# A change to a kernel

A Trainium2 kernel in Tile for eight cores. Each change is traced through the code before it is run; then its result is given, and at the end why.

## The inputs

From the reference program:

~~~python
D_MODEL = 2048
BATCH = 1
SEQ = 512
DEPTH = 2
GRID_W = 64
CTX_LEN = 256
HEAD_DIM = 128
Q_BLOCK = 128
ROPE_BASE = 10000.0
EPS = 1e-6
NEG_INF = -1e30
A_HEADS = 8
A_QK_DIM = 64
A_V_DIM = 128
B_HEADS = 8
B_KV_HEADS = 2
WINDOW = 128
NBAND = (WINDOW + Q_BLOCK - 1) // Q_BLOCK
PAD = NBAND * Q_BLOCK
BAND = (2 * NBAND + 1) * Q_BLOCK
C_HEADS = 8
C_KV_HEADS = 2
D_HEADS = 8
D_Q_RANK = 512
D_KV_RANK = 256
D_NOPE = 128
D_ROPE = 64
D_V = 128
A_Q = A_HEADS * 2 * A_QK_DIM
A_K = A_HEADS * 2 * A_QK_DIM
A_V = A_HEADS * A_V_DIM
A_IN = A_Q + A_K + A_V
B_Q = B_HEADS * HEAD_DIM
B_K = B_KV_HEADS * HEAD_DIM
B_V = B_KV_HEADS * HEAD_DIM
B_IN = B_Q + B_K + B_V
C_Q = C_HEADS * HEAD_DIM
C_K = C_KV_HEADS * HEAD_DIM
C_V = C_KV_HEADS * HEAD_DIM
C_IN = C_Q + C_K + C_V
D_IN = D_Q_RANK + D_KV_RANK + D_ROPE
MIX_WIDTH = A_HEADS * A_V_DIM + B_HEADS * HEAD_DIM
EVEN_IN = A_IN + B_IN + MIX_WIDTH
ODD_IN = C_IN + D_IN + MIX_WIDTH
N_EVEN = (DEPTH + 1) // 2
N_ODD = DEPTH // 2
def setup_float32(seed: int = 0) -> dict:
    key = jax.random.key(0)
    ks = jax.random.split(key, 23)
    n = lambda k, shape, s: jax.random.normal(k, shape, jnp.float32) * s
    gain = lambda k, shape: 1.0 + 0.02 * jax.random.normal(k, shape, jnp.float32)
    return {
        "x": n(ks[0], (BATCH, SEQ, D_MODEL), 1.0),
        "c": n(ks[1], (BATCH, D_MODEL), 1.0),
        "ctx": n(ks[2], (BATCH, CTX_LEN, D_MODEL), 1.0),
        "c_ctx": n(ks[3], (D_MODEL,), 1.0),
        "w_mod": n(ks[4], (DEPTH, D_MODEL, 3 * D_MODEL), 0.5 * D_MODEL ** -0.5),
        "b_mod": n(ks[5], (DEPTH, 3 * D_MODEL), 0.01),
        "norm_g": gain(ks[6], (DEPTH, D_MODEL)),
        "w_o": n(ks[7], (DEPTH, MIX_WIDTH, D_MODEL), MIX_WIDTH ** -0.5),
        "final_g": gain(ks[8], (D_MODEL,)),
        "e_w_in": n(ks[9], (N_EVEN, D_MODEL, EVEN_IN), D_MODEL ** -0.5),
        "a_lam_q1": n(ks[10], (N_EVEN, A_QK_DIM), 0.1),
        "a_lam_k1": n(ks[11], (N_EVEN, A_QK_DIM), 0.1),
        "a_lam_q2": n(ks[12], (N_EVEN, A_QK_DIM), 0.1),
        "a_lam_k2": n(ks[13], (N_EVEN, A_QK_DIM), 0.1),
        "a_sub_g": gain(ks[14], (N_EVEN, A_V_DIM)),
        "b_sink": n(ks[15], (N_EVEN, B_HEADS), 1.0),
        "o_w_in": n(ks[16], (N_ODD, D_MODEL, ODD_IN), D_MODEL ** -0.5),
        "c_q_g": gain(ks[17], (N_ODD, HEAD_DIM)),
        "c_k_g": gain(ks[18], (N_ODD, HEAD_DIM)),
        "d_q_a_g": gain(ks[19], (N_ODD, D_Q_RANK)),
        "d_kv_a_g": gain(ks[20], (N_ODD, D_KV_RANK)),
        "d_w_q_b": n(ks[21], (N_ODD, D_Q_RANK, D_HEADS * (D_NOPE + D_ROPE)), D_Q_RANK ** -0.5),
        "d_w_kv_b": n(ks[22], (N_ODD, D_KV_RANK, D_HEADS * (D_NOPE + D_V)), D_KV_RANK ** -0.5),
    }
def setup_float32(seed=0):
    import zlib
    import numpy as np
    out = dict(_drawn_inputs(seed))
    spreads = {}
    factors = {'b_mod': 8.0,
     'norm_g': 8.0,
     'final_g': 23.87,
     'a_lam_q1': 8.0,
     'a_lam_k1': 3.508,
     'a_lam_q2': 200.0,
     'a_lam_k2': 3.92,
     'a_sub_g': 8.0,
     'b_sink': 8.0,
     'c_q_g': 8.0,
     'c_k_g': 8.0,
     'd_q_a_g': 8.0,
     'd_kv_a_g': 8.0,
     'd_w_q_b': 5.155}
    for name, (base, spread) in spreads.items():
        noise = np.random.default_rng([zlib.crc32(name.encode()), seed]).standard_normal(out[name].shape)
        drawn = base * np.exp(spread * noise) if base else spread * noise
        out[name] = __import__('jax').numpy.asarray(drawn.astype(out[name].dtype))
    for name, factor in factors.items():
        out[name] = (out[name] * factor).astype(out[name].dtype)
    return out
def setup_inputs():
    return {k: jnp.asarray(v).astype(jnp.bfloat16) for k, v in setup_float32(0).items()}
~~~

## The kernel

This version passes the check below. Parts that the changes do not touch are left out, as marked.

~~~python
import math
import ml_dtypes
import numpy as np
import concourse.tile as tile
from concourse import bass, mybir
F32 = mybir.dt.float32
BF = mybir.dt.bfloat16
HF = mybir.dt.float16
ACT = mybir.ActivationFunctionType
ALU = mybir.AluOpType
AX = mybir.AxisListType
EPS = 1e-6
GROUPS = [list(range(8))]
# ... lines 14 to 23 left out
def _bc(a, d, n):
    shape = list(a.shape)
# ... lines 26 to 56 left out
def kernel(tc, ins, outs):
# ... lines 58 to 60 left out
    pdve = nc.vector.partition_id()
# ... lines 62 to 66 left out
    ident_d = nc.inline_tensor(np.eye(128, dtype=np.float32).astype(bf), "ident")
# ... lines 68 to 77 left out
    with ExitStack() as es:
        cp = es.enter_context(tc.sbuf_pool(name="const", bufs=1))
        wp = es.enter_context(tc.sbuf_pool(name="weights", bufs=1))
# ... lines 81 to 86 left out
        po = es.enter_context(tc.psum_pool(name="po", bufs=1))
        region = [tc.manual_schedule()]
        region[0].__enter__()
        manual = {"PE", "DVE"}
# ... lines 91 to 98 left out
        def pj():
            return ppj.tile([128, 1024], F32, name="pj")
        def tps(dt=HF):
            return ptp.tile([128, 1024], dt, name="tps")
        def ops():
            return po.tile([128, 512], F32, name="ops")
        loads = []
        wait_load = mybir.DependencyInfo(mybir.DependencyClass.Sync, mybir.DependencyReason.DATA)
        def kslices(dst, src):
            return nc.sync.dma_start(out=dst, in_=src.rearrange("(k p) n -> p k n", p=128))
        def paced(dst, src):
            nk, n = dst.shape[1], dst.shape[2]
            step = nk if nk * n <= 1024 else max(2, 2048 // n)
            for k in range(0, nk, step):
                e = min(nk, k + step)
                i = kslices(dst[:, k:e, :], src[128 * k:128 * e, :])
                if len(loads) > 1:
# ... lines 116 to 146 stand in the diff
        identb = cp.tile([128, 128], BF, name="identb")
        nc.scalar.dma_start(out=identb[:], in_=ident_d[:])
        vrow = ap.tile([100, 128], BF, name="kvs")
        nc.scalar.dma_start(out=vrow[0:96, :], in_=ins["b_mod"][:].rearrange("l (t p) -> (l t) p", p=128))
        nc.scalar.dma_start(out=vrow[96:100, :], in_=ins["norm_g"][:].rearrange("l (t p) -> (l t) p", p=128))
        def load_wm(name, parts):
            t = wp.tile([128, 16, len(parts), 256], BF, name=name)
            for i, (l, sec) in enumerate(parts):
                nc.sync.dma_start(
                    out=t[:, :, i, :],
                    in_=ins["w_mod"][l][:, bass.ds(psp * 256 + 2048 * sec, 256)].rearrange("(p k) n -> p k n", k=16))
            return t
        xnat = ap.tile([128, 6, 256], BF, name="xnat")
        nc.sync.dma_start(out=xnat[:, 0:4, :], in_=ins["x"][0].rearrange("(t p) n -> p t n", p=128))
        nc.sync.dma_start(out=xnat[:, 4:6, :], in_=ins["ctx"][0].rearrange("(t p) n -> p t n", p=128))
        wmA = [load_wm("t1", [(0, 0)]), load_wm("t6", [(0, 1)])]
        w0 = ins["e_w_in"][0]
        W0a = wp.tile([128, 16, 4, 128], BF, name="t4")
        def load_a(s):
            kslices(W0a[:, :, s, :], w0[:, bass.ds(psp * 128 + 1024 * s, 128)])
        load_a(2)
        load_a(0)
        ident = cp.tile([128, 128], HF, name="ident")
        nc.vector.tensor_copy(ident[:], identb[:])
# ... lines 171 to 178 left out
        def rsqrt(dst, src):
            n = src.shape[1]
            nc.gpsimd.tensor_tensor(out=dst, in0=src, in1=mhalf[0:src.shape[0], 0:n], op=ALU.pow)
        def block(outs_, n, stream=None):
            return tc.collective(replica_groups=GROUPS, shared_outs=outs_, sems=n, stream=stream)
        def bcast(cc, i, dst, src, pat="R p f -> S p R f"):
            inc = cc.remote_dma_broadcast_einops(dst, src, remote_sem=cc.sems[i], repeat=pat)
            cc.wait_inc(cc.sems[i], inc, acquire=[dst])
        def allgather(dst, src, stream=None):
            with block([dst], 1, stream) as cc:
                bcast(cc, 0, dst, src)
# ... lines 190 to 199 left out
        def load_vT():
            t_ = tps(BF)
            nc.tensor.transpose(t_[:, 0:100], vrow[:], identb[0:100, 0:100])
            nc.vector.tensor_copy(vT[:], t_[:, 0:100])
            nc.vector.tensor_copy(bm[:], vT[:, 0:96].rearrange("p (a j) -> p a j", j=16)[:, :, bass.ds(pdve * 2, 2)])
# ... lines 205 to 220 left out
        for t in range(2):
            t_ = tps(BF)
            for j in range(6):
                nc.tensor.transpose(t_[:, 128 * j:128 * j + 128], xnat[:, j, 128 * t:128 * t + 128], identb[:])
            nc.vector.tensor_copy(xT[:, t, :], t_[:, 0:768])
            nc.scalar.activation(sq[:, t, :], t_[:, 0:768], ACT.Square, scale=0.0625)
        def stats_send(cc, i, got, n):
# ... lines 228 to 233 left out
            nc.scalar.copy(row[:, 0:n], ps[0:1, 0:n])
# ... lines 235 to 250 left out
        def rstd_bcast(got):
# ... lines 252 to 255 left out
            ps = pj()
            for j in range(6):
                nc.tensor.matmul(ps[:, 128 * j:128 * j + 128], lhsT=onesf[:], rhs=dg[:, j, :], start=True, stop=True)
            nc.scalar.copy(rb[:], ps[:, 0:768])
            rbo = tp.tile([98, 96], F32, name="rbo", bufs=1)
            nc.gpsimd.memset(rbo[96:98, :], 1.0)
            nc.vector.tensor_copy(rbo[0:96, 0:64], rb[0:96, bass.ds(pdve * 64, 64)])
            nc.vector.tensor_copy(rbo[0:96, 64:96], rb[0:96, bass.ds(pdve * 32 + 512, 32)])
# ... lines 264 to 281 left out
        hlo = wp.tile([128, 2, 8, 770], HF, name="lo")
# ... lines 283 to 299 left out
        HI = [hgs[0][:], hgs[1][:]]
# ... lines 301 to 304 left out
        nc.sync.dma_start(out=townt[:], in_=own_d[bass.ds(psp * 96, 96), :])
        nc.sync.dma_start(out=oc[:], in_=oc_d[:])
        lamv = cp.tile([128, 4, 64], BF, name="lamv")
        for i, nm in enumerate(["a_lam_q1", "a_lam_k1", "a_lam_q2", "a_lam_k2"]):
            nc.sync.dma_start(out=lamv[:, i, :], in_=_bc(ins[nm][0:1, :], 0, 128))
        sinkb = cp.tile([128, 1], BF, name="sinkb")
        nc.sync.dma_start(out=sinkb[:], in_=_bc(ins["b_sink"][0:1, bass.ds(psp, 1)], 0, 128))
        subg = cp.tile([128, 1], BF, name="subg")
        nc.sync.dma_start(out=subg[:], in_=ins["a_sub_g"][0].rearrange("(p o) -> p o", o=1))
        mask = cp.tile([128, 256], BF, name="mask")
        nc.sync.dma_start(out=mask[:], in_=mask_d[:])
        tabT = cp.tile([128, 4, 512], F32, name="tabT")
        nc.sync.dma_start(out=tabT[0:1, 0, 0:8].bitcast(HF)[:, 0:8], in_=hgs[1][0:1, 0, 0:8])
        load_a(1)
        nc.sync.dma_start(out=tabT[:], in_=full_d[:].rearrange("p (t n) -> p t n", t=4))
        later = [(0, 2), (1, 2), (1, 0), (1, 1)]
        wml = [load_wm("t1", [later[0]])]
        W0g = wp.tile([128, 16, 2, 128], BF, name="t6")
        for s in range(2):
            kslices(W0g[:, :, s, :], w0[:, bass.ds(psp * 128 + 4608 + 1024 * s, 128)])
        wml.append(load_wm("t1", [later[1]]))
# ... lines 326 to 335 stand in the diff
            tb = tp.tile([128, 256], F32, name="ropeb", bufs=1)
            va = ta[0:p, 0:g * 2 * h].rearrange("p (g t f) -> p g t f", g=g, t=2)
            vb = tb[0:p, 0:g * 2 * h].rearrange("p (g t f) -> p g t f", g=g, t=2)
            nc.vector.tensor_tensor(out=va, in0=src,
                                    in1=_bc(_bc(cos.unsqueeze(1).unsqueeze(1), 1, g), 2, 2), op=ALU.mult)
            sb = _bc(sin.unsqueeze(1), 1, g)
            nc.vector.scalar_tensor_tensor(out=vb[:, :, 0, :], in0=src[:, :, 1, :], scalar=-1.0, in1=sb,
                                           op0=ALU.mult, op1=ALU.mult)
            nc.vector.tensor_tensor(out=vb[:, :, 1, :], in0=src[:, :, 0, :], in1=sb, op=ALU.mult)
            nc.gpsimd.tensor_tensor(out=dst, in0=va, in1=vb, op=ALU.add)
# ... lines 346 to 349 left out
        def ropeT(dst, src, ps, kind, p=128, scale=1.0):
# ... lines 351 to 354 left out
            nc.vector.scalar_tensor_tensor(out=qs[0:p, :], in0=ps[0:p, :], scalar=scale, in1=tabT[0:p, 2 * kind + 1, :],
                                           op0=ALU.mult, op1=ALU.mult)
            nc.gpsimd.tensor_tensor(out=dst, in0=qc[0:p, :], in1=qs[0:p, :], op=ALU.add)
        def project(s, parts, W, n):
            last = len(parts) - 1
            for i, h in enumerate(parts):
                for R in range(8):
                    a, z, k = (i == 0 and R == 0), (i == last and R == 7), 2 * R + i % 2
                    nc.tensor.matmul(s[:, 0:512], lhsT=W(k), rhs=h[:, R, 0:512], start=a, stop=z)
                    if n > 512:
# ... lines 365 to 371 stand in the diff
            u = tp.tile([128, 768], F32, name="u")
            nc.vector.tensor_tensor(out=u[:, 0:n], in0=s[:, 0:n], in1=rb[:, 0:n], op=ALU.mult)
            nc.scalar.activation(u[:, 0:512], u[:, 0:512], ACT.Identity, bias=bcols[:, 0:1])
            if n > 512:
                nc.vector.tensor_scalar(u[:, 512:n], u[:, 512:n], bcols[:, 1:2], None, op0=ALU.add)
            return u
        fill = Filler()
        qkT = ap.tile([128, 3, 2, 768], HF, name="qkT")
        vA = ap.tile([128, 6, 128], HF, name="vA")
        gT = ap.tile([128, 2, 768], HF, name="gT")
        SB = 128 ** -0.5
        def gen_v():
            s = scores()
            yield from project(s, HI, lambda k: W0a[:, k, 2, :], 768)
            u = denorm(s, 768)
            raw = tp.tile([128, 768], HF, name="raw", bufs=1)
            nc.scalar.copy(raw[:], u[:])
            def post():
                t_ = tps()
# ... lines 391 to 397 stand in the diff
            u = denorm(s, 768)
            def post():
                ropeT(u[:, 0:512], u[:, 0:512], rope_mm(u[:, 0:512], kind), kind, scale=scale)
# ... lines 401 to 407 stand in the diff
            u = denorm(s, n)
            th = tp.tile([128, 768], HF, name="gth", bufs=1)
            nc.scalar.activation(th[:, 0:n], u[:, 0:n], ACT.Tanh, scale=0.5)
            nc.vector.scalar_tensor_tensor(out=gT[:, h, 0:n], in0=th[:, 0:n], scalar=1.0, in1=u[:, 0:n],
                                           op0=ALU.add, op1=ALU.mult)
        after = mybir.DependencyInfo(mybir.DependencyClass.NoSync, mybir.DependencyReason.DATA)
        def hold(i, prev, engine):
            if prev is not None and engine not in manual:
                tc.add_manual_dep(i.ins, prev.ins.name, after, reason="order")
        def own_slices(parts, name, prev=None):
            o = ap.tile([128, 2, 8, 98], HF, name=name)
            for t in range(2):
                for d, w, src in ((0, 64, bass.ds(pdve * 64, 64)), (64, 32, bass.ds(pdve * 32 + 512, 32)),
                                  (96, 2, slice(768, 770))):
                    i = nc.vector.tensor_copy(o[:, t, :, d:d + w], parts[t][:, :, src])
                    hold(i, prev, "DVE")
            return o
        kvg_t = []
        def gen_mod(i):
            l, sec = later[i]
# ... lines 428 to 439 stand in the diff
            s = pj()
            for i, h in enumerate((hi, lo)):
                for t in range(2):
                    for R in range(8):
# ... lines 444 to 456 stand in the diff
                ps = ops()
                nc.tensor.matmul(ps[0:96, :], lhsT=lh2[:], rhs=ssb[0:98, :], start=True, stop=True)
                kf = tp.tile([96, 256], F32, name="ckn", bufs=1)
                rope(kf[:].rearrange("p (g t f) -> p g t f", g=2, t=2),
                     ps[0:96, 0:256].rearrange("p (g t f) -> p g t f", g=2, t=2),
                     townt[:, 64:128], townt[:, 128:192], 2, 64)
                kvn = tp.tile([96, 768], HF, name="nat", bufs=1)
                nc.scalar.copy(kvn[:, 512:768], ps[0:96, 256:512])
                nc.scalar.copy(kvn[:, 0:256], kf[:])
                nc.vector.tensor_tensor(out=kvn[:, 256:512], in0=kf[:], in1=kvn[:, 0:256], op=ALU.subtract)
                def post2():
                    t_ = tps()
                    for j in range(6):
                        nc.tensor.transpose(t_[:, 96 * j:96 * j + 96], kvn[:, 128 * j:128 * j + 128], ident[0:96, 0:96])
                    kvs = ap.tile([128, 576], HF, name="kvs")
                    nc.scalar.copy(kvs[:], t_[:, 0:576])
# ... lines 473 to 480 stand in the diff
            nc.vector.tensor_reduce(out=nm[:], in_=s_view, axis=AX.X if len(s_view.shape) == 2 else AX.XY,
                                    op=ALU.max, negate=True)
            if sinkcol is not None:
                nc.vector.tensor_scalar(nm[:], nm[:], sinkcol[:, 1:2], None, op0=ALU.min)
            if not isinstance(scale, float):
                nc.vector.tensor_scalar(nm[:], nm[:], scale, None, op0=ALU.mult)
            P = tp.tile([128, 768], HF, name="P", bufs=3)
            sm = sp.tile([128, 1], F32, name="sm")
            pv = P[:, 0:n]
            if len(s_view.shape) == 3:
# ... lines 491 to 496 left out
            return P, sm
        flip = [0]
        def evac(dst, src):
            flip[0] ^= 1
            if flip[0]:
                nc.vector.tensor_copy(dst, src)
            else:
                nc.scalar.copy(dst, src)
# ... lines 505 to 531 left out
        def p_transposes(P, n, kp, t_=None):
            nk = n // kp
            t_ = t_ or tps()
            PT = tp.tile([128, 1024], HF, name="PT")
            for j0, j1 in ((0, 4), (4, nk)):
                if j0 < j1:
                    for j in range(j0, j1):
                        nc.tensor.transpose(t_[0:kp, 128 * j:128 * j + 128], P[:, kp * j:kp * j + kp], ident[:])
                    evac(PT[0:kp, 128 * j0:128 * j1], t_[0:kp, 128 * j0:128 * j1])
            return PT, nk
        def A_values(ti, PT, nk):
            kt0 = 0 if ti < 4 else 4
            o = ops()
            for j in range(nk):
                nc.tensor.matmul(o[:, 0:128], lhsT=PT[:, 128 * j:128 * j + 128], rhs=vA[:, kt0 + j, :],
                                 start=(j == 0), stop=(j == nk - 1))
# ... lines 548 to 553 left out
            rsqrt(rs[:], e[:])
            y = tp.tile([128, 128], HF, name="y")
            nc.vector.tensor_scalar(y[:], o[:, 0:128], rs[:], None, op0=ALU.mult)
            return y
        def A_out(ti, y):
            t2 = tps()
            nc.tensor.transpose(t2[:, 0:128], y[:], ident[:])
            return put_y(ti, 0, t2[:, 0:128], sg[:])
        v_last = [None]
        def v_out(o, PT, nk, kp, vparts):
            for j in range(nk):
# ... lines 565 to 577 stand in the diff
            nc.vector.tensor_tensor(out=lamp[:, i, :], in0=lamv[:, 2 * i, :], in1=lamv[:, 2 * i + 1, :], op=ALU.mult)
        nc.vector.reduce_sum(out=lams[:], in_=lamp[:], axis=AX.X)
        lame = cp.tile([128, 2], F32, name="lame")
        nc.scalar.activation(lame[:], lams[:], ACT.Exp)
        nlam = cp.tile([128, 1], F32, name="nlam")
        nc.vector.tensor_tensor(out=nlam[:], in0=lame[:, 1:2], in1=lame[:, 0:1], op=ALU.subtract)
        nc.vector.tensor_scalar(nlam[:], nlam[:], -0.2, None, op0=ALU.add)
        sink = cp.tile([128, 2], F32, name="sink")
        nc.vector.tensor_copy(sink[:, 0:1], sinkb[:])
        nc.vector.tensor_scalar(sink[:, 1:2], sinkb[:], -1.0, None, op0=ALU.mult)
        kap = cp.tile([128, 4], F32, name="kap")
        nc.vector.tensor_scalar(kap[:, 0:1], nlam[:], -1.0, nlam[:], op0=ALU.mult, op1=ALU.max)
        nc.vector.tensor_scalar(kap[:, 0:1], kap[:, 0:1], 1.0, None, op0=ALU.add)
        nc.vector.reciprocal(kap[:, 1:2], kap[:, 0:1])
        nc.vector.tensor_tensor(out=kap[:, 2:3], in0=kap[:, 1:2], in1=nlam[:], op=ALU.mult)
# ... lines 593 to 613 stand in the diff
        cc = yblock.__enter__()
        bcast(cc, 0, ygs[0][:], ysrc[:, 0, :])
        w1 = ins["o_w_in"][0]
        W1b = wp.tile([128, 16, 384], BF, name="t4")
        W1x = wp.tile([128, 16, 832], BF, name="lo")
        paced(W1x[:, :, 0:512], w1[:, 1536:2048])
        paced(W1x[:, :, 512:832], w1[:, 2048:2368])
        paced(W1b[:, :, 128:384], w1[:, 1280:1536])
        paced(W1b[:, :, 0:128], w1[:, bass.ds(psp * 128, 128)])
        wo0 = wp.tile([128, 16, 256], BF, name="wo0")
        paced(wo0[:], ins["w_o"][0])
        W1g = wp.tile([128, 16, 2, 128], BF, name="t6")
        for s in range(2):
            paced(W1g[:, :, s, :], w1[:, bass.ds(psp * 128 + 2368 + 1024 * s, 128)])
        wqb = wp.tile([128, 4, 192], BF, name="wqb")
        paced(wqb[:], ins["d_w_q_b"][0][:, bass.ds(psp * 192, 192)])
        wkvb = wp.tile([128, 2, 256], BF, name="wkvb")
        paced(wkvb[:], ins["d_w_kv_b"][0][:, bass.ds(psp * 256, 256)])
        W1ck = wp.tile([128, 16, 256], BF, name="t1")
        paced(W1ck[:], w1[:, 1024:1280])
        gqb = cp.tile([128, 1], BF, name="gqb")
        nc.sync.dma_start(out=gqb[:], in_=ins["c_q_g"][0].rearrange("(p o) -> p o", o=1))
        gqc = cp.tile([128, 1], F32, name="gqc")
        nc.vector.tensor_copy(gqc[:], gqb[:])
        gk = cp.tile([96, 128], BF, name="gk")
        nc.sync.dma_start(out=gk[:], in_=_bc(ins["c_k_g"][0:1, :], 0, 96))
        gqa = cp.tile([96, 512], BF, name="gqa")
        nc.sync.dma_start(out=gqa[:], in_=_bc(ins["d_q_a_g"][0:1, :], 0, 96))
        gkva = cp.tile([96, 256], BF, name="gkva")
# ... lines 643 to 663 stand in the diff
                nc.vector.reciprocal(r[:], sm[:])
                nc.vector.tensor_scalar(P[:, 0:n], P[:, 0:n], r[:], None, op0=ALU.mult)
                return P, n
            return finish
        def B_scores(ti):
            qc = slice(128 * ti, 128 * ti + 128)
            s = scores()
            pairs = [(0, kTB), (0, kTBl), (1, kTB)]
            if ti < 4:
                a, b = max(0, ti - 1), min(4, ti + 2)
                tiles = list(range(a, b)) + [4, 5]
                for j, kt in enumerate(tiles):
# ... lines 676 to 682 left out
            else:
                tiles = [4, 5]
                for i, (q, kk) in enumerate(pairs):
                    nc.tensor.matmul(s[:, 0:256], lhsT=qkT[:, 2, q, qc], rhs=kk[:, 512:768], start=(i == 0), stop=(i == 2))
            n = 128 * len(tiles)
            P, sm = softmax(s[:, 0:n], n, sink)
            return normalise(P, sm, n), tiles
        def gen_oproj(s, wo, yg, half, t, n, first, last):
            for R in range(8):
                i = 8 * half + R
                for d0 in range(0, n, 512):
# ... lines 694 to 700 stand in the diff
                                               in1=xT[:, t, a:b], op0=ALU.mult, op1=ALU.add)
        def gen_half0():
            for t in range(2):
                s = pj()
# ... lines 705 to 719 stand in the diff
            put_y(ti, 1, o, 0.5)
        bcast(cc, 1, ygs[1][:], ysrc[:, 1, :])
        yblock.__exit__(None, None, None)
        fill.drain()
        order("SP", "Pool")
        so = [pj(), scores()]
        for t in range(2):
            for _ in gen_oproj(so[t], wo0, ygs[1], 1, t, 768, 8, 15):
                pass
        hs = new_hs("hown")
        got1 = stats_got()
        hgs = []
        for t in range(2):
# ... lines 733 to 735 left out
            hgs.append(ap.tile([128, 8, 770], HF, name="big%d" % t))
# ... lines 737 to 740 left out
        HI = [hgs[0][:], hgs[1][:]]
        hown = own_slices(HI, "hown2")
# ... lines 743 to 758 left out
        own_done = nc.scalar.copy(ssb[:, 0:512], sB[0:98, 0:512])
        nc.vector.tensor_copy(ssb[:, 512:1344], sA[0:98, 0:832])
        def gen_cq():
            s = pj()
            yield from project(s, HI, lambda k: W1b[:, k, 0:128], 512)
            u = denorm(s, 512)
            qsq = tp.tile([128, 512], HF, name="gth", bufs=1)
            nc.scalar.activation(qsq[:], u[:, 0:512], ACT.Square, scale=0.0625)
            nc.vector.tensor_scalar(u[:, 0:512], u[:, 0:512], gqc[:], None, op0=ALU.mult)
            def post():
                ropeT(qTC, u[:, 0:512], rope_mm(u[:, 0:512], 1), 1)
                pst = ops()
                for ti in range(4):
                    nc.tensor.matmul(pst[:, ti:ti + 1], lhsT=qsq[:, 128 * ti:128 * ti + 128], rhs=onesb[:],
                                     start=True, stop=True)
# ... lines 774 to 786 stand in the diff
        pq, pk, pc = sA[:, 0:512], sA[:, 512:832], sB
        st = sp.tile([96, 4], F32, name="st")
        jk = tp.tile([96, 512], HF, name="gth", bufs=1)
        nc.scalar.activation(jk[:], pq[0:96, :], ACT.Square, scale=512 ** -0.5, accum_out=st[:, 0:1])
        nc.scalar.activation(jk[:, 0:256], pk[0:96, 0:256], ACT.Square, scale=256 ** -0.5, accum_out=st[:, 1:2])
        for h in range(2):
            nc.scalar.activation(jk[:, 0:128], pc[0:96, 128 * h:128 * h + 128], ACT.Square, scale=128 ** -0.5,
                                 accum_out=st[:, 2 + h:3 + h])
        nc.vector.tensor_scalar(st[:], st[:], EPS, None, op0=ALU.add)
        rst = sp.tile([96, 4], F32, name="rst")
        rsqrt(rst[:], st[:])
        nat = tp.tile([96, 1344], HF, name="nat", bufs=1)
        nc.vector.scalar_tensor_tensor(out=nat[:, 0:512], in0=pq[0:96, :], scalar=rst[:, 0:1], in1=gqa[:],
                                       op0=ALU.mult, op1=ALU.mult)
        nc.vector.scalar_tensor_tensor(out=nat[:, 512:768], in0=pk[0:96, 0:256], scalar=rst[:, 1:2], in1=gkva[:],
                                       op0=ALU.mult, op1=ALU.mult)
        ckn = tp.tile([96, 256], F32, name="ckn", bufs=1)
        for h in range(2):
            nc.vector.scalar_tensor_tensor(out=ckn[:, 128 * h:128 * h + 128], in0=pc[0:96, 128 * h:128 * h + 128],
                                           scalar=rst[:, 2 + h:3 + h], in1=gk[:], op0=ALU.mult, op1=ALU.mult)
        rope(nat[:, 768:1024].rearrange("p (g t f) -> p g t f", g=2, t=2),
             ckn[:].rearrange("p (g t f) -> p g t f", g=2, t=2), townt[:, 64:128], townt[:, 128:192], 2, 64)
# ... lines 809 to 815 stand in the diff
        kvs1 = ap.tile([128, 384], HF, name="kvs")
        nc.scalar.copy(kvs1[:], t_[:, 0:384])
        kvg1 = ap.tile([128, 8, 384], HF, name="kvgc")
        kvg = ap.tile([128, 8, 544], HF, name="kvg")
        lat = block([kvg1[:], kvg[:]], 2, "kv")
        cc = lat.__enter__()
        bcast(cc, 0, kvg1[:], kvs1[:])
        t_ = tps()
        for j in range(4):
            nc.tensor.transpose(t_[:, 64 * j:64 * j + 64], nat[0:64, 128 * j:128 * j + 128], ident[0:64, 0:64])
        for j in range(2):
            nc.tensor.transpose(t_[:, 256 + 96 * j:352 + 96 * j], nat[:, 512 + 128 * j:640 + 128 * j],
                                ident[0:96, 0:96])
        nc.tensor.transpose(t_[0:64, 448:544], nat[:, 1280:1344], ident[0:96, 0:96])
        kvs2 = ap.tile([128, 544], HF, name="kvs2")
        nc.gpsimd.memset(kvs2[64:128, 448:544], 0.0)
        nc.vector.tensor_copy(kvs2[:, 0:448], t_[:, 0:448])
        nc.scalar.copy(kvs2[0:64, 448:544], t_[0:64, 448:544])
        bcast(cc, 1, kvg[:], kvs2[:])
        lat.__exit__(None, None, None)
        fill.drain()
        kTC = ap.tile([128, 768], HF, name="kTB")
        vTC = ap.tile([128, 768], HF, name="vTB")
        for dst, c0 in ((kTC, 0), (vTC, 192)):
            nc.vector.tensor_copy(dst[:].rearrange("p (r n) -> p r n", n=96), kvg1[:, :, bass.ds(head * 96 + c0, 96)])
        vC = ap.tile([96, 8, 128], HF, name="vA")
        t_ = tps()
        for R in range(8):
            nc.tensor.transpose(t_[0:96, 128 * R:128 * R + 128], vTC[:, 96 * R:96 * R + 96], ident[:])
        nc.scalar.copy(vC[:], t_[0:96, :].rearrange("p (j n) -> p j n", n=128))
        SD = 192 ** -0.5
        kTD = ap.tile([128, 8, 96], HF, name="kTD")
        vD = ap.tile([96, 8, 128], HF, name="vB")
        def gen_D():
            s = sq_ = pj()
            for j in range(4):
# ... lines 852 to 866 stand in the diff
                    nc.tensor.matmul(s[:, 512 * hh:512 * hh + 384], lhsT=wkvb[:, j, 0:128],
                                     rhs=kvg[:, 4 * hh:4 * hh + 4, 256 + 96 * j:352 + 96 * j],
# ... lines 869 to 875 stand in the diff
                    nc.tensor.matmul(s[0:96, 128 * R:128 * R + 128], lhsT=kvg[:, R, 256 + 96 * j:352 + 96 * j],
# ... lines 877 to 883 stand in the diff
                out=ysrc1[:, h, 128 * ti:128 * ti + 128], in0=src, scalar=0.5,
                in1=gT[:, h, 128 * ti:128 * ti + 128], op0=ALU.mult, op1=ALU.mult)
        def C_scores(ti):
            s = scores()
            for d0, w in ((0, 512), (512, 256)):
                nc.tensor.matmul(s[:, d0:d0 + w], lhsT=qTC[:, 128 * ti:128 * ti + 128], rhs=kTC[:, d0:d0 + w],
                                 start=True, stop=True)
            return normalise(*softmax(s[:, 0:768], 768, scale=rq[:, ti:ti + 1]), 768)
        def D_scores(ti):
            qc = slice(128 * ti, 128 * ti + 128)
# ... lines 894 to 902 left out
            P = tp.tile([128, 768], HF, name="P", bufs=3)
            sm = sp.tile([128, 1], F32, name="sm")
            nc.scalar.activation(P[:].rearrange("p (a b) -> p a b", a=2), sv, ACT.Exp, bias=nm[:], scale=SD,
                                 accum_out=sm[:])
            return normalise(P, sm, 768)
        wo1 = wp.tile([128, 16, 256], BF, name="wo0")
        wo1_load = kslices(wo1[:], ins["w_o"][1])
        tc.add_manual_dep(wo1_load.ins, own_done.ins.name, wait_load, reason="pace")
        yg1 = [ap.tile([128, 8, 512], HF, name="big%d" % h) for h in range(2)]
        got2 = stats_got()
        fin = wp.tile([128, 2, 8, 512], BF, name="lo")
        last = block([yg1[0][:], yg1[1][:], got2[:], fin[:]], 5)
        cc = last.__enter__()
        fill.add(gen_D())
        steps = [(C_scores, vC, 0, t) for t in range(4)] + [(D_scores, vD, 1, t) for t in range(4)]
        order("PE", "SP", "Pool", "Activation", "DVE")
# ... lines 919 to 934 stand in the diff
            put_y1(ti, h, o)
            if i == 3:
                bcast(cc, 0, yg1[0][:], ysrc1[:, 0, :])
            if i == 5:
                fill.add(*[gen_oproj(so[t], wo1, yg1[0], 0, t, 512, 0, 15) for t in range(2)])
        bcast(cc, 1, yg1[1][:], ysrc1[:, 1, :])
        fill.drain()
        order("SP", "Pool")
        for t in range(2):
            for _ in gen_oproj(so[t], wo1, yg1[1], 1, t, 512, 0, 15):
# ... lines 945 to 953 left out
        for ti in range(4):
# ... lines 955 to 957 left out
        ob = ap.tile([128, 4, 256], BF, name="xnat")
        for ti in range(4):
# ... lines 960 to 973 left out
~~~

## The check

Each version is built for the chip and then run in the instruction-level simulator with its race detector on. The run must end, and the outputs must be finite and agree with the reference within bounds. A version can fail by a data race, a semaphore race, a deadlock, NaN or inf, wrong values, a read of memory that it has not written, or a refusal by the build. The simulator fills memory that was never written with NaN and refuses most reads of bytes that still belong to an earlier tile. Tile gives a tile its slot at its first write; tiles of one tag take their slots in the order in which the code first writes them, while other ready work may be reordered; a deadlock over slots is found when the kernel is built.

## Change 1, to the kernel above

~~~diff
--- before.py
+++ after.py
@@ -116,31 +116,40 @@
                     tc.add_manual_dep(i.ins, loads[-2].ins.name, wait_load, reason="pace")
                 loads.append(i)
         class Filler:
-            def __init__(self, gens=()):
-                self.gens = list(gens)
+            def __init__(self):
+                self.gens = []
                 self.post = []
+                self.clock = 0.0
+                self.done = 0
             def add(self, *gens):
                 self.gens.extend(gens)
-            def later(self, n, fn):
-                self.post.append([n, fn])
-            def tick(self):
+            def later(self, us, fn):
+                self.post.append([self.clock + us, fn])
+            def spend(self, us):
+                self.clock += us
                 for p in list(self.post):
-                    p[0] -= 1
-                    if p[0] <= 0:
+                    if p[0] <= self.clock:
                         self.post.remove(p)
                         p[1]()
-            def run(self, n):
-                for _ in range(n):
-                    while self.gens:
-                        try:
-                            next(self.gens[0])
-                            break
-                        except StopIteration:
-                            self.gens.pop(0)
-                    self.tick()
+            def step(self):
+                try:
+                    self.spend(next(self.gens[0]))
+                except StopIteration:
+                    self.gens.pop(0)
+                    self.done += 1
+            def run(self, us):
+                end = self.clock + us
+                while self.clock < end and self.gens:
+                    self.step()
+                self.spend(max(0.0, end - self.clock))
+            def until(self, n):
+                while self.done < n:
+                    self.step()
             def drain(self):
-                while self.gens or self.post:
-                    self.run(1)
+                while self.gens:
+                    self.step()
+                while self.post:
+                    self.spend(0.5)
         cvec = cp.tile([128, 2, 16], BF, name="cvec")
         nc.scalar.dma_start(out=cvec[:, 0, :], in_=ins["c"][0].rearrange("(p k) -> p k", k=16))
         nc.scalar.dma_start(out=cvec[:, 1, :], in_=ins["c_ctx"][:].rearrange("(p k) -> p k", k=16))
@@ -326,10 +335,10 @@
         load_a(3)
         W0v = wp.tile([128, 16, 256], BF, name="wo0")
         kslices(W0v[:], w0[:, 4352:4608])
+        W0k = wp.tile([128, 16, 256], BF, name="t1")
+        kslices(W0k[:], w0[:, 4096:4352])
         wml.append(load_wm("t1", [later[2]]))
         wml.append(load_wm("t1", [later[3]]))
-        W0k = wp.tile([128, 16, 256], BF, name="t1")
-        kslices(W0k[:], w0[:, 4096:4352])
         def rope(dst, src, cos, sin, g, h):
             p = src.shape[0]
             ta = tp.tile([128, 256], F32, name="ropea", bufs=1)
@@ -365,7 +374,7 @@
                         nc.tensor.matmul(s[:, 512:n + 2], lhsT=W(k), rhs=h[:, R, 512:n + 2], start=a, stop=z)
                     else:
                         nc.tensor.matmul(s[:, 512:514], lhsT=W(k), rhs=h[:, R, 768:770], start=a, stop=z)
-                    yield
+                    yield 0.4 if n > 512 else 0.28
         def denorm(s, n):
             bcols = sp.tile([128, 2], F32, name="bc")
             nc.vector.tensor_copy(bcols[:], s[:, n:n + 2])
@@ -391,7 +400,7 @@
                 for j in range(6):
                     nc.tensor.transpose(t_[:, 128 * j:128 * j + 128], raw[:, 128 * j:128 * j + 128], ident[:])
                 nc.scalar.copy(vA[:], t_[:, 0:768].rearrange("p (j n) -> p j n", n=128))
-            fill.later(10, post)
+            fill.later(3.2, post)
         def gen_qk(pool, w, slot, kind, scale):
             s = pool()
             yield from project(s, HI + LO, lambda k: W0a[:, k, w, :], 768)
@@ -401,7 +410,7 @@
                 nc.gpsimd.tensor_scalar(u[:, 512:768], u[:, 512:768], scale, None, op0=ALU.mult)
                 nc.scalar.copy(qkT[:, slot, 0, :], u[:])
                 nc.vector.tensor_tensor(out=qkT[:, slot, 1, :], in0=u[:], in1=qkT[:, slot, 0, :], op=ALU.subtract)
-            fill.later(6, post)
+            fill.later(2.6, post)
         def gen_gate(W, h, hg, n):
             s = pj()
             yield from project(s, hg, lambda k: W[:, k, h, :], n)
@@ -428,12 +437,12 @@
             ps = ops()
             for t in range(2):
                 mod_mm(ps, 4 * t, wml[i], 0, t)
-                yield
             for t in range(2):
                 mod_fin(ps, 4 * t, l * 6 + t * 3 + sec)
             if i == 3:
                 for t in range(2):
                     mod_cols(1, t)
+            yield 1.2
         def gen_own0():
             hi = own_slices(HI, "hown", lh2_0)
             lo = own_slices(LO, "hown2", lh2_0)
@@ -444,13 +453,13 @@
                         nc.tensor.matmul(s[0:98, 0:256], lhsT=h[:, t, R, :], rhs=W0k[:, 2 * R + t, :],
                                          start=(i == t == R == 0), stop=(i == t == 1 and R == 7))
                         if R % 2:
-                            yield
+                            yield 0.27
             for t in range(2):
                 for R in range(8):
                     nc.tensor.matmul(s[0:98, 256:512], lhsT=hi[:, t, R, :], rhs=W0v[:, 2 * R + t, :],
                                      start=(t == R == 0), stop=(t == 1 and R == 7))
                     if R % 2:
-                        yield
+                        yield 0.27
             ssb = tp.tile([128, 512], F32, name="rqc", bufs=1)
             nc.scalar.copy(ssb[0:98, :], s[0:98, 0:512])
             def post():
@@ -473,8 +482,8 @@
                     kvg = ap.tile([128, 8, 576], HF, name="kvg")
                     kvg_t.append(kvg)
                     allgather(kvg[:], kvs[:], "kv")
-                fill.later(10, post2)
-            fill.later(3, post)
+                fill.later(5.5, post2)
+            fill.later(1.0, post)
         ysrc = ap.tile([128, 2, 768], HF, name="hs")
         def softmax(s_view, n, sinkcol=None, scale=1.0):
             nm = sp.tile([128, 1], F32, name="nm")
@@ -565,13 +574,28 @@
                 v_last[0] = nc.tensor.matmul(o, lhsT=vparts[j], rhs=PT[0:kp, 128 * j:128 * j + 128],
                                              start=(j == 0), stop=(j == nk - 1))
             return o
+        head = pdve // 4
+        kTB = ap.tile([128, 768], HF, name="kTB")
+        kTBl = ap.tile([128, 768], HF, name="kTBl")
+        vB = ap.tile([128, 6, 128], HF, name="vB")
+        def B_keys():
+            kvg0 = kvg_t[0][:]
+            vTB = ap.tile([128, 768], HF, name="vTB")
+            for dst, j0 in ((kTB, 0), (kTBl, 2), (vTB, 4)):
+                for a, b, n, d in ((0, 512, 64, 0), (512, 768, 32, 64)):
+                    nc.vector.tensor_copy(dst[:, a:b].rearrange("p (r n) -> p r n", n=n),
+                                          kvg0[:, :, bass.ds(head * 96 + 96 * j0 + d, n)])
+            t_ = tps()
+            for j in range(6):
+                nc.tensor.transpose(t_[:, 128 * j:128 * j + 128], vTB[:, 128 * j:128 * j + 128], ident[:])
+            nc.scalar.copy(vB[:], t_[:, 0:768].rearrange("p (j n) -> p j n", n=128))
         fill.add(gen_v(), gen_qk(scores, 0, 0, 0, 0.125), gen_mod(0), gen_qk(scores, 1, 1, 0, 1.0), gen_mod(1),
-                 gen_gate(W0g, 0, HI, 768), gen_mod(2), gen_qk(pj, 3, 2, 1, SB), gen_mod(3), gen_own0(),
-                 gen_gate(W0g, 1, HI, 768))
-        fill.run(10)
+                 gen_gate(W0g, 0, HI, 768), gen_own0(), gen_qk(pj, 3, 2, 1, SB), gen_mod(2), gen_gate(W0g, 1, HI, 768),
+                 gen_mod(3))
+        fill.run(4.0)
         lh2_0 = rstd_bcast(got0)
         order("PE", "SP", "Pool")
-        fill.run(40)
+        fill.until(3)
         lamp = cp.tile([128, 2, 64], F32, name="lamp")
         lams = cp.tile([128, 2], F32, name="lams")
         for i in range(2):
@@ -593,21 +617,24 @@
         nc.vector.tensor_scalar(kap[:, 3:4], kap[:, 1:2], kap[:, 1:2], 128 * EPS, op0=ALU.mult, op1=ALU.mult)
         sg = cp.tile([128, 1], F32, name="sg")
         nc.vector.tensor_scalar(sg[:], subg[:], 0.8 * 0.5, None, op0=ALU.mult)
-        fill.run(55)
+        fill.until(6)
         order("PE", "SP", "Pool", "Activation", "DVE")
         P = {0: A_scores(0)}
-        fill.run(8)
+        fill.run(4.0)
         for ti in range(6):
-            a, b, c = (8, 6, 5) if ti < 4 else (6, 4, 3)
+            a, b, c = (3.0, 0.8, 1.8) if ti < 4 else (1.6, 0.8, 1.6)
             p = P.pop(ti)()
             if ti < 5:
                 P[ti + 1] = A_scores(ti + 1)
+                fill.spend(2.0 if ti < 3 else 0.7)
             fill.run(a)
             PT, nk = p_transposes(*p, 128)
             fill.run(b)
             y = A_values(ti, PT, nk)
             fill.run(c)
             A_last = A_out(ti, y)
+            if ti == 4:
+                B_keys()
         fill.drain()
         ygs = [ap.tile([128, 8, 768], HF, name="big%d" % h) for h in range(2)]
         yblock = block([ygs[0][:], ygs[1][:]], 2)
@@ -643,21 +670,6 @@
         nc.sync.dma_start(out=gkva[:], in_=_bc(ins["d_kv_a_g"][0:1, :], 0, 96))
         fg = cp.tile([128, 256], BF, name="fg")
         nc.sync.dma_start(out=fg[:], in_=_bc(ins["final_g"][:].rearrange("(o n) -> o n", o=1), 0, 128))
-        kvg0 = kvg_t[0][:]
-        kTB = ap.tile([128, 768], HF, name="kTB")
-        kTBl = ap.tile([128, 768], HF, name="kTBl")
-        vTB = ap.tile([128, 768], HF, name="vTB")
-        head = pdve // 4
-        for dst, j0 in ((kTB, 0), (kTBl, 2), (vTB, 4)):
-            for a, b, n, d in ((0, 512, 64, 0), (512, 768, 32, 64)):
-                i = nc.vector.tensor_copy(dst[:, a:b].rearrange("p (r n) -> p r n", n=n),
-                                          kvg0[:, :, bass.ds(head * 96 + 96 * j0 + d, n)])
-                hold(i, A_last, "DVE")
-        vB = ap.tile([128, 6, 128], HF, name="vB")
-        t_ = tps()
-        for j in range(6):
-            nc.tensor.transpose(t_[:, 128 * j:128 * j + 128], vTB[:, 128 * j:128 * j + 128], ident[:])
-        nc.scalar.copy(vB[:], t_[:, 0:768].rearrange("p (j n) -> p j n", n=128))
         def normalise(P, sm, n):
             def finish():
                 r = sp.tile([128, 1], F32, name="rB")
@@ -694,7 +706,7 @@
                     d1 = min(n, d0 + 512)
                     hold(nc.tensor.matmul(s[:, d0:d1], lhsT=wo[:, i, 128 * t:128 * t + 128], rhs=yg[:, R, d0:d1],
                                           start=(i == first), stop=(i == last)), v_last[0], "PE")
-                yield
+                yield n / 1950
         def add_x(s, t):
             for v, (a, b) in enumerate([(0, 512), (512, 768)]):
                 nc.vector.scalar_tensor_tensor(out=xT[:, t, a:b], in0=s[:, a:b], scalar=modT[:, 3 * t + 2, v:v + 1],
@@ -705,15 +717,18 @@
                 yield from gen_oproj(s, wo0, ygs[0], 0, t, 768, 0, 7)
                 add_x(s, t)
         P = {0: B_scores(0), 1: B_scores(1)}
+        p = P[0][0]()
         tB = tps()
         fill.add(gen_half0())
         for ti in range(6):
-            p, tiles = P.pop(ti)
-            PT, nk = p_transposes(*p(), 128, tB)
+            tiles = P.pop(ti)[1]
+            PT, nk = p_transposes(*p, 128, tB)
+            if ti < 5:
+                p = P[ti + 1][0]()
             if ti < 4:
                 P[ti + 2] = B_scores(ti + 2)
             if ti >= 3:
-                fill.run(3)
+                fill.run(1.2)
             if ti in (0, 4):
                 oB = ops()
             o = v_out(oB[:, 128 * (ti % 4):128 * (ti % 4) + 128], PT, nk, 128, [vB[:, kt, :] for kt in tiles])
@@ -774,13 +789,13 @@
                 stq = sp.tile([128, 4], F32, name="stq")
                 nc.vector.tensor_scalar(stq[:], pst[:, 0:4], 256.0, 128 * EPS, op0=ALU.mult, op1=ALU.add)
                 rsqrt(rq[:], stq[:])
-            fill.later(8, post)
+            fill.later(2.6, post)
         rq = cp.tile([128, 4], F32, name="rq")
         q1T = ap.tile([128, 3, 768], HF, name="qkT")
         qTC, qTD, qpT = q1T[:, 0, 0:512], q1T[:, 1, 0:512], q1T[0:64, 2, 0:512]
         gT = ap.tile([128, 2, 768], HF, name="gT")
         fill.add(gen_cq(), gen_gate(W1g, 0, HI, 512), gen_gate(W1g, 1, HI, 512))
-        fill.run(6)
+        fill.run(1.7)
         nc.tensor.matmul(sB[0:96, 0:512], lhsT=lh2h[:], rhs=ssb[:, 0:512], start=True, stop=True)
         nc.tensor.matmul(sA[0:96, 0:512], lhsT=lh2h[:], rhs=ssb[:, 512:1024], start=True, stop=True)
         nc.tensor.matmul(sA[0:96, 512:832], lhsT=lh2h[:], rhs=ssb[:, 1024:1344], start=True, stop=True)
@@ -809,7 +824,7 @@
         nc.scalar.copy(nat[:, 1024:1280], pc[0:96, 256:512])
         rope(nat[:, 1280:1344].rearrange("p (g t f) -> p g t f", g=1, t=2),
              pk[0:96, 256:320].rearrange("p (g t f) -> p g t f", g=1, t=2), townt[:, 0:32], townt[:, 32:64], 1, 32)
-        fill.run(10)
+        fill.run(2.8)
         t_ = tps()
         for j in range(4):
             nc.tensor.transpose(t_[:, 96 * j:96 * j + 96], nat[:, 768 + 128 * j:896 + 128 * j], ident[0:96, 0:96])
@@ -852,15 +867,15 @@
                 nc.tensor.matmul(s[:, 0:512], lhsT=wqb[:, j, 0:128], rhs=kvg[:, :, 64 * j:64 * j + 64],
                                  start=(j == 0), stop=(j == 3))
             nc.vector.tensor_copy(qTD, s[:, 0:512])
-            yield
+            yield 1.05
             for j in range(4):
                 nc.tensor.matmul(s[0:64, 512:1024], lhsT=wqb[:, j, 128:192], rhs=kvg[:, :, 64 * j:64 * j + 64],
                                  start=(j == 0), stop=(j == 3))
             praw = tp.tile([128, 768], F32, name="u")
             nc.scalar.copy(praw[0:64, 0:512], s[0:64, 512:1024])
-            yield
+            yield 1.05
             ropeT(qpT, praw[0:64, 0:512], rope_mm(praw[0:64, 0:512], 0, 64, sq_[:, 0:512]), 0, 64)
-            yield
+            yield 0.55
             s = pj()
             for hh in range(2):
                 for j in range(2):
@@ -869,7 +884,7 @@
                                      start=(j == 0), stop=(j == 1))
             for hh in range(2):
                 evac(kTD[:, 4 * hh:4 * hh + 4, :], s[:, 512 * hh:512 * hh + 384].rearrange("p (r n) -> p r n", n=96))
-            yield
+            yield 0.8
             s = pj()
             for R in range(8):
                 for j in range(2):
@@ -877,7 +892,7 @@
                                      rhs=wkvb[:, j, 128:256], start=(j == 0), stop=(j == 1))
             for hh in range(2):
                 evac(vD[:, 4 * hh:4 * hh + 4, :], s[0:96, 512 * hh:512 * hh + 512].rearrange("p (r n) -> p r n", n=128))
-            yield
+            yield 1.1
         ysrc1 = ap.tile([128, 2, 512], HF, name="hs")
         def put_y1(ti, h, src):
             nc.vector.scalar_tensor_tensor(
@@ -919,16 +934,19 @@
         P = {0: C_scores(0)}
         fill.run(1)
         P[1] = C_scores(1)
+        p = P.pop(0)()
         tC = tps()
         for i, (f, v, h, ti) in enumerate(steps):
             if i == 2:
                 fill.drain()
                 s = pj()
                 so = [s[:, 0:512], s[:, 512:1024]]
-            PT, nk = p_transposes(*P.pop(i)(), 96, tC)
+            PT, nk = p_transposes(*p, 96, tC)
+            if i < 7:
+                p = P.pop(i + 1)()
             if i < 6:
                 P[i + 2] = steps[i + 2][0](steps[i + 2][3])
-            fill.run(2 if i < 4 else 4)
+            fill.run(2.0 if i < 4 else 1.0)
             if ti == 0:
                 oC = ops()
             o = v_out(oC[:, 128 * ti:128 * ti + 128], PT, nk, 96, [v[:, R, :] for R in range(8)])
~~~

### Trace

**1. The hunks in order.**
- `Filler`: the count of ticks becomes a clock in microseconds at trace time. New methods are `spend`, `step` and `until`. No memory is touched.
- Weight loads: `W0k` (tag `t1` in `wp`, `bufs=1`) moves ahead of `wml[2]` and `wml[3]`.
- `project`, `gen_mod`, `gen_own0`, `gen_oproj`, `gen_D`: yields carry times. `gen_mod` loses its middle yield and ends with one.
- `fill.later` delays: 10→3.2, 6→2.6, 10→5.5, 3→1.0, 8→2.6.
- `B_keys` (tags `kTB`, `kTBl`, `vTB`, `vB`, one `tps`) moves from after A into A's loop at `ti == 4`. `head` moves up, and the `hold` calls go.
- The filler list is reordered: `gen_own0` comes before `gen_qk(pj, 3, ...)`, and `gen_mod(2)` and `gen_mod(3)` come later.
- B and C loops: `finish` of tile i+1 is called before the scores of i+2.
- The `fill.run` arguments change.

**2. Filler mechanics.** `step` calls `next(self.gens[0])`, and on `StopIteration` pops and adds to `done`. Can `until` index an empty list? Eleven generators are added and the calls are `until(3)` and `until(6)`, so no. `drain` empties `gens`, then spends 0.5 until `post` is empty. `post2`, added from inside `post`, is caught by the same loop. `spend` iterates over a copy and removes before it calls. Every yield that the filler consumes now has a number; `gen_half0` and `gen_cq` pass them on by `yield from`. The two direct `for _ in gen_oproj` loops ignore the value.

**3. Slot `t1`.** The write order is now wmA[0], wml[0], wml[1], W0k, wml[2], wml[3], W1ck. PE reads in filler order: mod(0), mod(1), own0 (`W0k[:, 2 * R + t, :]`), mod(2), mod(3). The orders agree. On the SP queue, wml[2]'s load waits for own0's matmuls, and wml[3]'s for mod(2)'s. Does own0 need a load queued behind them? It reads `W0k` and `W0v`, both issued earlier, and `townt` earlier still. `gen_qk(pj, 3, 2, 1, SB)` uses `load_a(3)` and the gates use `W0g`, also earlier. No cycle.

**4. What A needs before it starts.** `until(3)` ends v, qk0 and mod(0); `until(6)` ends qk1, mod(1) and gate0. qk0's post is due 2.6 after its end: mod(0) spends 1.2, and qk1's fourth step (1.6) carries the clock past it. qk1's post is due 2.6 after its end: mod(1) gives 1.2, and gate0 has 16 steps of 0.4. `gen_v`'s post (3.2) falls inside qk0's 32 steps. So `qkT` slots 0 and 1, `vA` and `gT[:, 0]` are all written in the trace before `A_scores(0)`. At `fill.run(4.0)` before `rstd_bcast`, ten or eleven of `gen_v`'s sixteen steps run, so no `denorm` reads `rb` before its writer.

**5. Is `kvg_t[0]` filled when `B_keys` indexes it?** own0 has 16 + 8 yields of 0.27, or 6.48. `fill.run(4.0)` takes 15 (4.05), leaving 9 (2.43). At ti=0, `spend(2.0)` adds no steps; `run(3.0)` ends own0 at 2.43 and takes two qk2 steps. `run(0.8)` reaches +1.2 after own0's end and fires `post` (due +1.0), which schedules `post2` at +6.7. `run(1.8)` reaches about +3.6. At ti=1, `spend(2.0)` gives +5.6, and the third 0.4 step of `run(3.0)` passes 6.7. `post2` therefore appends at ti=1, three tiles ahead of `B_keys` at ti=4. No `IndexError`, even with a rounding step either way.

**6. Does `B_keys` wait on something behind it?** Its DVE copies wait for the `"kv"` allgather, traced at ti=1. wml[3]'s load on SP waits for mod(2)'s matmuls on PE. The next run executes mod(2), still at ti=2. gate1's 16 steps and mod(3) fit by ti=3's 15 further steps after ti=2's five. All are ahead of `B_keys`. mod(3) calls `mod_cols(1, t)` after sections (1,2), (1,0) and (1,1) have been finished, so those inputs exist.

**7. `B_keys` memory.** `kTB`, `kTBl` and `vB` are declared outside and first written inside; their readers `B_scores` and `v_out` come after A. Later tiles of those tags (`kTC`, `vTC`, `vD`) come much later in writing order. `kvg` is read only there before the second `kvg`. Its four-byte PSUM question does not arise: transposes write the HF `tps` tile whole, at unit step with 128 even columns, which the Trainium skill's PSUM page gives as placing each element at its own address. The removed `hold` only acts if `engine not in manual`; `order("PE", ..., "DVE")` precedes the loop, and data dependencies remain on `kvg`. `head` is the same expression defined earlier, still visible to `kTC`.

**8. Single-slot tags with deferred readers.** `ssb` in own0 is tagged `rqc` with `bufs=1`, and its matmul is in `post`. Could a tile of the same tag be written in between? The next 1.0 us holds only qk2 projection steps; qk1's post is long done and qk2's is over 12 us off. `ops()` is one tile: `gen_mod` now finishes matmuls and `mod_fin` before yielding, so no post can take `ops` between them. `A_values` holds `o` only within one call. `kvn` (`nat`) is written in `post` and read in `post2`, with no other `nat` writer between. `A_scores` and `rope_mm` pools are left out, but posts still fire only between complete calls.

**9. Layer 1 projection.** `run(1.7)` takes 7 steps of 0.28 from `gen_cq`. `run(2.8)` takes the other 9 (2.52), then `denorm`, then at least one gate step with a new `pj`. Are `sA` and `sB` still read after that? All reads of `pq`, `pk`, `pc` precede `run(2.8)`. The gate's `pj` waits on `denorm`'s reads, whose DVE predecessors depend only on earlier work. `qsq` takes `gth` (`bufs=1`) after the `jk` accesses. The gate's `th` takes it after 16 steps, 4.48 us, while the post that reads `qsq` fires at 2.6 during the drain. Ordered without a cycle.

**10. B loop.** `p = P[0][0]()` normalises tile 0. Trip 0 pops index 0, transposes, calls `P[1][0]()`, then writes scores for 2. Trip 3 finishes 4 and writes 5. Trip 5 skips both. Each `finish` runs once. The `P` tag has three slots and at most tiles i, i+1, i+2 are live. `tB`, `oB` stay open across `fill.run(1.2)`, but `gen_half0` takes only `pj`.

**11. C and D loop.** `run(1)` takes one `gen_D` step (1.05). Trip 0's `run(2.0)` takes steps 2, 3 and 4 (2.4); trip 1 takes step 5 and ends it. Trip 2 drains, then writes `D_scores(0)`, so `kTD`, `qTD`, `qpT` and `vD` exist. `oC` is open during trips 0 and 1: does `gen_D` take `ops`? Its `rope_mm` is handed `sq_[:, 0:512]`, so its product needs no new tile, and no post is pending after the earlier drain. `P.pop(i + 1)` is filled at trip i−1 (`P[7]` at i=5, popped at i=6). `gen_oproj` added at i=5 accumulates in two separate banks of one `pj`, first at R=0 as earlier.

**12. Weighing.** No fault was followed to an end. The riskiest new access is `kvg_t[0][:]` in `B_keys`; it closes with `fill.later(5.5, post2)` firing at ti=1. The remaining risk lies in pool depths and helper bodies that are left out. The forecast is a pass.

Verdict before the run: it passes the check (chance of passing: 86 in 100).

### Result

The version passed the check.

## Why change 1 passed

A near version deadlocked:

~~~text
concourse.bass_interp.DeadlockException: Deadlock detected!
Tile ops_1119 (needed by I-1120, InstMatmult from kernel.py::555) is waiting for a slot of tag 'ops' (without tag= or offset=, a tile's tag is its name) of pool 'po' (bufs=1); all of that tag's slots are held by ops_1086.
Tile t6_1403 (needed by I-1404, InstDMACopy from kernel.py::108) is waiting for a slot of tag 't6' (without tag= or offset=, a tile's tag is its name) of pool 'weights' (bufs=1); all of that tag's slots are held by t6_332.
If the tiles on a line above must be live at the same time, raise bufs= for their tag or give some of them another tag.
[cut]
~~~

From that version to this one:

~~~diff
--- before.py
+++ after.py
@@ -438,5 +438,4 @@
             for t in range(2):
                 mod_mm(ps, 4 * t, wml[i], 0, t)
-                yield 0.6
             for t in range(2):
                 mod_fin(ps, 4 * t, l * 6 + t * 3 + sec)
@@ -444,4 +443,5 @@
                 for t in range(2):
                     mod_cols(1, t)
+            yield 1.2
         def gen_own0():
             hi = own_slices(HI, "hown", lh2_0)
~~~

The easiest place to break is `gen_mod`. It takes `ps = ops()`, and `po` has `bufs=1`, so no other `ops` tile can be written until `mod_fin` has read this one. Change 1 leaves no yield between `ps = ops()` and `mod_fin`; the only yield is the closing `yield 1.2`.

The near version kept `yield 0.6` after each `mod_mm`. By hand count, `gen_qk(pj, 3, 2, 1, SB)` takes its last step in `run(3.0)` at ti=2. The following `run(0.8)` would run its tail, take both 0.6 yields and stop before `mod_fin`. `A_values` then asks for `o = ops()` while that `ps` is still held, and `mod_fin` is traced only in the next run.

The message names this wait: `ops_1119`, needed by an InstMatmult, is blocked by `ops_1086`. Line 555 is the matmul of `A_values` into `o`: it is line 546 of the starting kernel, change 1 moves it down by 9, and the diff above leaves it there. The holder is the `ps` of `gen_mod(2)`: by the same count `gen_mod(3)` passes from `ops()` to `mod_fin` inside one `run(1.8)` at ti=3, and the other `ops` users printed for this phase finish within one call. The `t6` line follows: `W1g` waits for `W0g`, whose last reader, gate 1, comes later.

The rule is from the message and the code: a tag's only slot must be released by work ordered before its next user. The starting kernel also yielded inside `gen_mod`, but its tick counts brought `mod_fin` of mod(2) to tick 103 and of mod(3) to tick 137, both before the next `ops` user in A. The deadlock is found at build, so nothing reaches a chip.

The trace in hindsight. The forecast was right. Step 8 decided it: "`gen_mod` now finishes matmuls and `mod_fin` before yielding", which is the line the near version lacked. Its bearing on `A_values` was stated only as "`A_values` holds `o` only within one call"; the near run shows that side is the one that blocks. Step 12 ranked `kvg_t[0][:]` as the riskiest access instead.

Recounted and right: `post2` at +6.7 on ti=1, and qk2's 9, 15 and 8 steps. Two side remarks are false, without effect on the forecast. Step 7 says the transposes write the `tps` tile "whole"; they write columns 0 to 767 of 1024, which is all that the copy into `vB` reads. Step 8 says the 1.0 us after own0 holds "only qk2 projection steps"; `p_transposes` of ti=0 stands there too, but it writes only `PT` and a `tps` tile, so `rqc` is untouched. Step 8's pools and step 11's claim that `rope_mm` "needs no new tile" rested on left-out lines; the pass settles that neither blocks this build.

To carry over. When a filler's pacing or order changes, check each generator that holds a tile of a `bufs=1` tag across a yield. Where `order` fixes the order of the engines concerned, the main code between two `fill.run` calls must not need that slot before the generator's last read.
